# A change to a kernel

A Trainium2 kernel in raw Bass. Each change is traced through the code before it is run; then its result is given, and at the end why.

## The inputs

From the reference program:

~~~python
D_MODEL = 2048
BATCH = 1
SEQ = 256
DEPTH = 1
MLA_HEADS = 8
MLA_Q_RANK = 512
MLA_KV_RANK = 256
MLA_NOPE_DIM = 128
MLA_ROPE_DIM = 64
MLA_V_DIM = 128
MLA_QK_DIM = MLA_NOPE_DIM + MLA_ROPE_DIM
MLA_Q_BLOCK = 128
MOBA_HEADS = 8
MOBA_HEAD_DIM = 128
MOBA_BLOCK = 256
MOBA_TOPK = 3
MOBA_Q_CHUNK = 32
MLA_WIDTH = MLA_HEADS * MLA_V_DIM
MOBA_WIDTH = MOBA_HEADS * MOBA_HEAD_DIM
MIX_WIDTH = MLA_WIDTH + MOBA_WIDTH
IN_SPLITS = (MLA_Q_RANK, MLA_KV_RANK, MLA_ROPE_DIM, MOBA_WIDTH, MOBA_WIDTH, MOBA_WIDTH)
IN_PROJ_DIM = sum(IN_SPLITS)
FFN_DIM = 5632
ROPE_THETA = 10000.0
NORM_EPS = 1e-6
NEG_INF = -1e30
kernel_name = "hymba_mla_moba_macaron_block"
_drawn_inputs = setup_inputs
def setup_inputs(seed: int = 0) -> dict:
    key = jax.random.key(seed)
    ks = jax.random.split(key, 24)
    def w(k, fan_in, fan_out):
        return jax.random.normal(k, (DEPTH, fan_in, fan_out), jnp.float32) * fan_in ** -0.5
    def g(k, n):
        return 1.0 + 0.02 * jax.random.normal(k, (DEPTH, n), jnp.float32)
    return {
        "x": jax.random.normal(ks[0], (BATCH, SEQ, D_MODEL), jnp.float32),
        "ffn1_pre_g": g(ks[1], D_MODEL),
        "ffn1_w_gate": w(ks[2], D_MODEL, FFN_DIM),
        "ffn1_w_up": w(ks[3], D_MODEL, FFN_DIM),
        "ffn1_w_down": w(ks[4], FFN_DIM, D_MODEL),
        "ffn1_post_g": g(ks[5], D_MODEL),
        "mix_pre_g": g(ks[6], D_MODEL),
        "w_in": w(ks[7], D_MODEL, IN_PROJ_DIM),
        "mla_q_norm_g": g(ks[8], MLA_Q_RANK),
        "mla_kv_norm_g": g(ks[9], MLA_KV_RANK),
        "mla_w_uq": w(ks[10], MLA_Q_RANK, MLA_HEADS * MLA_QK_DIM),
        "mla_w_ukv": w(ks[11], MLA_KV_RANK, MLA_HEADS * (MLA_NOPE_DIM + MLA_V_DIM)),
        "mla_out_g": g(ks[12], MLA_WIDTH),
        "moba_out_g": g(ks[13], MOBA_WIDTH),
        "w_out": w(ks[14], MIX_WIDTH, D_MODEL),
        "mix_post_g": g(ks[15], D_MODEL),
        "ffn2_pre_g": g(ks[16], D_MODEL),
        "ffn2_w_gate": w(ks[17], D_MODEL, FFN_DIM),
        "ffn2_w_up": w(ks[18], D_MODEL, FFN_DIM),
        "ffn2_w_down": w(ks[19], FFN_DIM, D_MODEL),
        "ffn2_post_g": g(ks[20], D_MODEL),
    }
def setup_inputs(seed=0):
    import zlib
    import numpy as np
    out = dict(_drawn_inputs(seed))
    spreads = {}
    factors = {'ffn1_pre_g': 3.056,
     'ffn1_post_g': 4.423,
     'mla_q_norm_g': 6.387,
     'mla_kv_norm_g': 4.056,
     'mla_out_g': 22.667,
     'moba_out_g': 21.73,
     'mix_post_g': 10.629,
     'ffn2_pre_g': 19.875,
     'ffn2_post_g': 35.069}
    for name, (base, spread) in spreads.items():
        noise = np.random.default_rng([zlib.crc32(name.encode()), seed]).standard_normal(out[name].shape)
        drawn = base * np.exp(spread * noise) if base else spread * noise
        out[name] = __import__('jax').numpy.asarray(drawn.astype(out[name].dtype))
    for name, factor in factors.items():
        out[name] = (out[name] * factor).astype(out[name].dtype)
    return out
~~~

## The kernel

This version passes the check below. Parts that the changes do not touch are left out, as marked.

~~~python
from collections import namedtuple
from contextlib import ExitStack
import numpy as np
import concourse.bass as bass
from concourse import mybir
P = 128
TILES = 2
TOKENS = P * TILES
D = 2048
DC = D // P
FFN = 5632
FB = 256
N_FB = FFN // FB
FC = FFN // P
HEADS = 8
HD = 128
ROPE = 64
Q_RANK, KV_RANK = 512, 256
QC, KVC = Q_RANK // P, KV_RANK // P
BANK = 512
RAW = 4
PIECE = 2048
WARM = 20
SCRATCH = 1024
# ... lines 25 to 31 stand in the diff
EPS = 1e-6
MASKED = -1e30
MOBA_SCALE = float(HD) ** -0.5
MLA_SCALE = float(HD + ROPE) ** -0.5
IN_BLOCKS, UQ_BLOCKS, UKV_BLOCKS, OUT_BLOCKS = 8, 4, 4, 4
LAT = KV_RANK + ROPE
UQ_WIDTH = 2 * (HD + ROPE)
GU1 = 0
DOWN1 = GU1 + 4 * N_FB
DP = 32
IN = DOWN1 + DP
UQ = IN + 4 * IN_BLOCKS
UKV = UQ + UQ_BLOCKS
OUT = UKV + UKV_BLOCKS
GU2 = OUT + 4 * OUT_BLOCKS
DOWN2 = GU2 + 4 * N_FB
PIECES = DOWN2 + DP
HALF = DP // 2
B_GU1 = 0
B_IN = B_GU1 + N_FB
B_UQ = B_IN + IN_BLOCKS
B_UKV = B_UQ + UQ_BLOCKS
B_OUT = B_UKV + UKV_BLOCKS
B_GU2 = B_OUT
T_GU1 = 0
T_CQ = T_GU1 + N_FB
T_CKV = T_CQ + 1
T_QK = T_CKV + 1
T_UQ = T_QK + 4
T_UKV = T_UQ + UQ_BLOCKS
# ... lines 62 to 76 left out
def fills_before(first):
    return first // RAW - (2 * UNITS + 1 + DP // RAW) * (first >= IN)
def piece(first, i=0, step=0):
    return Piece(first + step * i, first % RAW, fills_before(first) + (step // RAW) * i, first % 2)
Unit = namedtuple("Unit", "u even")
FIRST, SECOND, LAST, TAIL = (Unit(n, n % 2 == 0) for n in (1, 2, UNITS, UNITS + 1))
LOOPS = (UNITS - 3) // 2
def unit_at(i, k):
    return Unit(i * 2 + (k + 3), k == 1)
def unit_behind(v):
    return Unit(v.u + 1, not v.even)
def down_chunks(n):
    return 2 * D_CHUNKS + 2 * (n % HALF)
L_A, L_B, L_C, L_D = range(PLAIN)
PLAIN_ROW = {L_D: 0, L_A: 1, L_B: 2, L_C: 3}
O_P3, O_P1, O_P7, O_P6, O_P2, O_P5, O_P4 = range(5, 12)
B_0, B_1, B_2, B_3 = range(12, 16)
MADE = {L_A: -1, O_P6: 0, L_B: 1, L_C: 2, O_P2: 3, O_P5: 4, L_D: 5, O_P4: 6}
USED = {L_A: 0, O_P6: 1, L_B: 2, O_P2: 3, L_C: 4, O_P5: 5, O_P4: 6, L_D: 7}
MADE_FIRST = {B_0: 0, O_P6: 1, B_1: 2, B_2: 3, O_P2: 4, O_P5: 5, B_3: 6, O_P4: 7, L_D: 8}
USED_FIRST = {B_0: 0, O_P6: 1, B_1: 2, O_P2: 3, B_2: 4, O_P5: 5, B_3: 6, O_P4: 7, L_D: 8}
MADE_TAIL = {L_A: -1, L_B: 0, L_C: 1}
USED_TAIL = {L_A: 0, L_B: 1, L_C: 2}
OP_COUNT = {O_P3: 1, O_P1: 2, O_P7: 3}
OP_TURN = {O_P3: 1, O_P1: 0, O_P7: 1, O_P6: 0, O_P2: 1, O_P5: 0, O_P4: 1}
A11, A21, A12, A22 = range(4)
S1, S2, S3, S4 = range(4)
FAR_BANK, X_BANK = 0, 5
R11, R12, R21, R22 = range(4)
D_ORDER = (O_P1, O_P3, O_P2, O_P7, O_P5, O_P6, O_P4)
D_GROUPS = 4
D_STEPS = len(D_ORDER) * D_GROUPS
D_HALF = D_STEPS // 2
# ... lines 110 to 116 stand in the diff
    ctx = ExitStack()
    with ctx:
        def sb(name, shape, dt=F32, stack=ctx):
            return stack.enter_context(nc.sbuf_tensor(name, shape, dt))
        def sem(name):
            return ctx.enter_context(nc.semaphore(name))
        sb("align_pad", [P, ALIGN_PAD // 4])
        with ExitStack() as s:
            normed = sb("normed", [P, PAIRS, 4, P], F32, s)
# ... lines 126 to 137 stand in the diff
            act_hi = sb("act_hi", [P, DC, TOKENS], F32R, s)
            act_lo = sb("act_lo", [P, DC, TOKENS], F32R, s)
        with ExitStack() as s:
            side_hi = sb("side_hi", [P, D_CHUNKS, TOKENS], F32R, s)
            side_lo = sb("side_lo", [P, D_CHUNKS, TOKENS], F32R, s)
            sums_hi = sb("sums_hi", [P, 4, D_PAIRS, P], F32R, s)
            sums_lo = sb("sums_lo", [P, 4, D_PAIRS, P], F32R, s)
            sums_late = sb("sums_late", [P, 4, D_PAIRS, P], F32, s)
        q2T = sb("q2T", [P, HEADS, TOKENS])
        k2T = sb("k2T", [P, HEADS, TOKENS])
        q2pT = sb("q2pT", [P, HEADS // 2, TOKENS])
        sb("q2p_pad", [P, HEADS // 2, TOKENS])
        v2 = sb("v2", [P, TILES, HEADS * HD])
        with ExitStack() as s:
            hidT = sb("hidT", [P, FC, TOKENS], F32, s)
        with ExitStack() as s:
            sb("first_hid", [P, 4, TOKENS], F32, s)
            ahead = sb("ahead", [P, RAW, PIECE], F32, s)
            a11_hi = sb("a11_hi", [P, PAIRS, P], F32R, s)
            a11_lo = sb("a11_lo", [P, PAIRS, P], F32R, s)
            kept7 = sb("kept7", [P, BANK], F32, s)
        with ExitStack() as s:
            mix_hi = sb("mix_hi", [P, DC // 2, TOKENS], F32R, s)
            mix_lo = sb("mix_lo", [P, DC // 2, TOKENS], F32R, s)
        qkT = sb("qkT", [P, 2 * HEADS, TOKENS])
        v1 = sb("v1", [P, TILES, HEADS * HD])
        heads = sb("heads", [P, TILES, D])
        k2pT = sb("k2pT", [P, 2, TOKENS])
        tab_q = sb("tab_q", [P, TILES, MLA_TAB])
        sb("hid_pad", [P, 320])
        with ExitStack() as s:
            hid_split = sb("hid_split", [P, 2, 2, 2, TOKENS], F32R, s)
        with ExitStack() as s:
            op_hi1 = sb("op_hi1", [P, OPERAND], F32R, s)
            silu = sb("silu", [P, TILES, FB], F32, s)
        with ExitStack() as s:
            sb("junk_at", [P, 2, 2, 2, TOKENS], F32, s)
            junk = sb("junk", [P, D], BF16, s)
        lat_hi = sb("lat_hi", [P, QC + KVC, TOKENS], F32R)
        lat_lo = sb("lat_lo", [P, QC + KVC, TOKENS], F32R)
        with ExitStack() as s:
            xT = sb("xT", [P, DC, TOKENS], F32, s)
        with ExitStack() as s:
            pair_hi = sb("pair_hi", [P, PAIRS, 4, P], F32R, s)
            pair_lo = sb("pair_lo", [P, PAIRS, 4, P], F32R, s)
            op_hi0 = sb("op_hi0", [P, OPERAND], F32R, s)
        op_hi = (op_hi0, op_hi1)
        with ExitStack() as s:
            sums_early = sb("sums_early", [P, 4, D_PAIRS, P], F32, s)
        with ExitStack() as s:
            scaled = sb("scaled", [P, TILES, D], F32, s)
        with ExitStack() as s:
            lat = sb("lat", [P, TILES, Q_RANK + KV_RANK + ROPE], F32, s)
        masked = sb("masked", [P, 2, 3 * P])
        probsT = sb("probsT", [P, 2, 3 * P])
        sb("lat_pad", [P, 128])
        turn_in = sb("turn_in", [P, TILES, BANK])
        rot_a = sb("rot_a", [P, BANK])
        rot_b = sb("rot_b", [P, BANK])
        tab_r = sb("tab_r", [P, TILES, MOBA_TAB])
        gain_row = sb("gain_row", [P, D])
        tab = sb("tab", [P, TILES, MOBA_TAB + MLA_TAB])
        with ExitStack() as s:
            end_parts = sb("end_parts", [P, 2, BANK], F32, s)
        probs = sb("probs", [P, 2, 3 * P])
        sb("probs_pad", [P, 192])
        with ExitStack() as s:
            hid = sb("hid", [P, TILES, FB], F32, s)
        sb("end_pad", [P, 64])
        sumsq = sb("sumsq", [P, TILES, 4])
        var = sb("var", [P, 10, TILES])
        peak = sb("peak", [P, 2, TILES])
        shift = sb("shift", [P, 2, TILES])
        total = sb("total", [P, 2, TILES])
        rtotal = sb("rtotal", [P, 2, TILES])
        sb("hid_rest", [P, TILES * FB - 128])
        ident = sb("ident", [P, P])
        mask = sb("mask", [P, 2 * P])
        gain = sb("gain", [P, G_ROWS])
# ... lines 217 to 224 stand in the diff
        rows_landed = [sem(f"rows_landed{t}") for t in range(TILES)]
        gains_landed = sem("gains_landed")
        tab_landed = sem("tab_landed")
        rows_spilled = sem("rows_spilled")
        gain_row_landed = sem("gain_row_landed")
        raw_landed = [sem(f"raw_landed{s}") for s in range(RAW)]
        stored = sem("stored")
        zeroed = sem("zeroed")
        consts_made = sem("consts_made")
        mask_cleared = sem("mask_cleared")
        hi_ready = sem("hi_ready")
        lo_ready = sem("lo_ready")
        mix_hi_half = sem("mix_hi_half")
        mix_lo_half = sem("mix_lo_half")
        hid_hi_ready = sem("hid_hi_ready")
        piece_used = sem("piece_used")
        tile0_done = sem("tile0_done")
        rows_ready = sem("rows_ready")
        quad_turned = sem("quad_turned")
        act_hi_ready = sem("act_hi_ready")
        act_ready = sem("act_ready")
        squared = sem("squared")
        var_ready = sem("var_ready")
        rs_ready = sem("rs_ready")
        silu_ready = sem("silu_ready")
        taken = sem("taken")
        turned = sem("turned")
        kept = sem("kept")
        tab_scaled = sem("tab_scaled")
        rot_step = sem("rot_step")
# ... lines 255 to 267 left out
        sum4_landed = sem("sum4_landed")
# ... lines 269 to 271 left out
        ahead_landed = [sem(f"ahead_landed{n}") for n in range(RAW)]
# ... lines 273 to 316 left out
        def turn_at(turn, k, j):
            bank = ((0, 6, 4, 6) if turn == 2 else (6, 4, 6, 4))[k] + j // 2
            return banks[:, bank, (j % 2) * TOKENS:(j % 2 + 1) * TOKENS]
# ... lines 320 to 327 left out
        def down_quad(q):
            at = DOWN_QUAD_AT[q] * D_OPERAND
            return raw[:, :, :].rearrange("p s n -> p (s n)")[:, at:at + D_OPERAND]\
                .rearrange("p (a n) -> p a n", a=D_PAIRS)
        def op_split_at(k):
            return op_split[:, k, :].rearrange("p (a n) -> p a n", a=D_PAIRS)
# ... lines 334 to 337 left out
        def quad_row(stage, v, q):
            return v.u * 4 + (4 * (ffn(stage) * UNITS - 1) + q)
        def pair_act(op, a):
            if op == O_P1:
                return a11_hi[:, a, :], a11_lo[:, a, :]
            if op in (O_P2, O_P4):
                t = 0 if op == O_P2 else 1
                return act_hi[:, 2 * a + 1, tile_of(t)], act_lo[:, 2 * a + 1, tile_of(t)]
            n = {O_P5: S1, O_P6: S2, O_P7: S3, O_P3: S4}[op]
            return pair_hi[:, a, n, :], pair_lo[:, a, n, :]
        def near_bank(v):
            return 2 if v.even else 6
        def op_slot(v, op):
            return (OP_TURN[op] + v.even) % 2
        def op_bank(v, op):
            if op in (O_P3, O_P2):
                return near_bank(v)
            if op in (O_P7, O_P4):
                return near_bank(v) + 1
            return X_BANK
        def made(stage, v, k):
            if v is FIRST:
                return stage + 13 + MADE_FIRST[k]
            return v.u * 8 + (stage + 7 + (MADE_TAIL if v is TAIL else MADE)[k])
        def used(stage, v, k):
            if v is FIRST:
                return stage + 13 + USED_FIRST[k]
            return v.u * 8 + (stage + 6 + (USED_TAIL if v is TAIL else USED)[k])
        def plain_turn(k):
            return {L_D: 0, L_A: 1, L_B: 0, L_C: 1}[k]
# ... lines 368 to 374 stand in the diff
        def near_block(v):
            return v.u * 2 + 2
        def far_block(v):
            return v.u * 2 + 3
        def unit_before(v):
            return Unit(v.u - 1, not v.even)
        def ffn(stage):
            return 0 if stage == GU1 else 1
        def per_unit(stage, u, count, n):
            return u * count + (ffn(stage) * count * UNITS - count + n)
        def down(stage):
            return 0 if stage == DOWN1 else 1
        def down_piece_of(stage, n):
            return Piece(stage + n, (4, 3)[n % 2], plain_fills(GU1 if stage == DOWN1 else GU2, TAIL, L_C) + n // 2,
                         n % 2)
        def down_group(n):
            return n // len(D_ORDER)
        def down_step(stage, n):
            return D_STEPS * down(stage) + n + 1
        def down_sum(stage, group, k):
            return 4 * (D_GROUPS * down(stage) + group) + k
        def side(stage, group, k):
            return 3 * (D_GROUPS * down(stage) + group) + k + 1
        def quad_loads(stage, group):
            return 16 * (QUAD_LOADS * down(stage) + UNITS + 1 + group)
        def down_bank(n):
            half, op = n // D_HALF, D_ORDER[n % len(D_ORDER)]
            if op == O_P2:
                return down_banks(half, 0)
            if op == O_P3:
# ... lines 405 to 433 left out
        def _(sp):
            def raw_free(pc):
                if not (isinstance(pc.index, int) and pc.index < RAW):
                    sp.wait_ge(lo_ready, pc.index - RAW + 1)
            def load(pc, width=PIECE):
                raw_free(pc)
                sp.dma_start(raw[:, pc.slot, 0:width], stream[bass.ds(pc.index, 1), :, 0:width]
                             .rearrange("o p n -> (o p) n")).then_inc(raw_landed[pc.slot], 16)
            def load_from(first, end):
                with sp.Fori(0, (end - first) // RAW) as i:
                    for n in range(RAW):
                        load(piece(first + n, i, RAW))
            def load_plain(stage, v, k):
                owner = v if k == L_D else unit_before(v)
                row = owner.u * PLAIN + (stage + 4 * DENSE - PLAIN + PLAIN_ROW[k])
                sp.dma_start(plain_raw(k), stream[bass.ds(row, 1), :, 0:PLAIN_WIDTH]
                             .rearrange("o p (c n) -> (o p) c n", c=PLAIN_CHUNKS))\
# ... lines 451 to 457 left out
            def load_unit(stage, v):
                behind = unit_behind(v)
                sp.wait_ge(op_lo_ready, per_unit(stage, v.u, 3, OP_COUNT[O_P7]))
                load_quad(stage, behind, R22)
# ... lines 462 to 467 left out
                load_quad(stage, behind, R21)
                sp.wait_ge(lo_ready, made(stage, v, O_P5))
                load_quad(stage, behind, R12)
                if v is FIRST:
                    sp.wait_ge(lo_ready, made(stage, v, O_P4))
                    load_quad(stage, behind, R11)
# ... lines 474 to 477 left out
                else:
# ... lines 479 to 481 left out
                    load_quad(stage, behind, R11)
                sp.wait_ge(lo_ready, made(stage, behind, L_A))
                load_plain(stage, behind, L_C)
            def load_units(stage):
# ... lines 486 to 490 left out
                for n, q in enumerate((R22, R11, R12, R21)):
                    sp.wait_ge(lo_ready, stage + 9 + n)
                    load_quad(stage, FIRST, q)
                    if n < RAW - 1:
# ... lines 495 to 506 left out
                load_down_quad(down_stage, 0, R11)
                load_down_quad(down_stage, 0, R22)
# ... lines 509 to 511 left out
                load_down_quad(down_stage, 0, R12)
                load_down_quad(down_stage, 0, R21)
# ... lines 514 to 519 left out
            def load_down(stage, n):
                pc = down_piece_of(stage, n)
                sp.dma_start(raw[:, pc.slot, :], stream[pc.index, :, :]).then_inc(plain_landed[pc.split], 16)
            def load_down_quad(stage, group, q):
                row = 8 * UNITS + 4 * (D_GROUPS * down(stage) + group) + q
                sp.dma_start(down_quad(q), paired[row, :, 0:D_OPERAND].rearrange("p (a n) -> p a n", a=D_PAIRS))\
# ... lines 526 to 529 left out
            def load_down_stage(stage, gain_row_use):
# ... lines 531 to 535 left out
                for n in range(1, D_STEPS):
# ... lines 537 to 551 left out
                    if op == O_P7 and not last:
                        sp.wait_ge(down_sum_ready, down_sum(stage, group, 3))
                        load_down_quad(stage, group + 1, R22)
                    elif op == O_P5 and not last:
                        sp.wait_ge(down_lo_ready, down_step(stage, n))
                        load_down_quad(stage, group + 1, R12)
                    elif op == O_P6 and not last:
                        sp.wait_ge(down_sum_ready, down_sum(stage, group, 4))
                        sp.wait_ge(down_lo_ready, down_step(stage, n))
                        load_down_quad(stage, group + 1, R11)
                    elif op == O_P4 and not last:
                        sp.wait_ge(down_lo_ready, down_step(stage, n))
                        load_down_quad(stage, group + 1, R21)
            def load_mix_first():
                sp.wait_ge(down_lo_ready, D_STEPS)
                for n in range(RAW):
                    if n == RAW - 1:
                        sp.wait_ge(lo_ready, IN)
                    pc = piece(IN + n)
                    sp.dma_start(raw[:, pc.slot, :], stream[pc.index, :, :]).then_inc(raw_landed[pc.slot], 16)
# ... lines 572 to 577 left out
            sp.dma_start(raw[:, 0, 0:PIECE // 2], stream[0, :, 0:PIECE // 2]).then_inc(first_landed, 16)
            for n in range(RAW):
# ... lines 580 to 582 left out
                if n == 0:
                    sp.dma_start(raw[:, 0, PIECE // 2:], stream[0, :, PIECE // 2:]).then_inc(raw_landed[0], 16)
            load(piece(RAW))
            for t in range(TILES):
                sp.dma_start(rows[:, t, :], x_dram[:, t, :]).then_inc(rows_landed[t], 16)
            for n in range(RAW + 1, 3 * RAW):
# ... lines 589 to 601 left out
            load_from(OUT, GU2 + 3 * RAW)
# ... lines 603 to 610 left out
        def _(pool):
# ... lines 612 to 625 left out
            def inverse_rms(job, parts, width, factor, col=0):
                c = factor ** -2
                for n in range(parts):
                    for t in range(TILES):
# ... lines 630 to 632 left out
                        if n == 0:
                            step(nc.gpsimd.tensor_scalar(var[:, job, one], sumsq[:, one, col], c / width, c * EPS,
                                                         ALU.mult, ALU.add))
                        else:
                            step(nc.gpsimd.tensor_scalar(var[:, job, one], sumsq[:, one, n], c / width,
                                                         var[:, job, one], ALU.mult, ALU.add))
# ... lines 639 to 641 left out
            def add_quads(stage, v):
                pool.wait_ge(sum_ready, per_unit(stage, v.u, 2, 1))
                nc.gpsimd.dma_start(quad_raw(R12), paired[bass.ds(quad_row(stage, v, R11), 1), :, :]
                                    .rearrange("o p n -> (o p) n"), accum_op=ALU.add,
                                    max_dma_last_dim=2 * OPERAND).then_inc(sum1_landed, 16)
                pool.wait_ge(lo_ready, made(stage, v, O_P6))
                nc.gpsimd.dma_start(quad_raw(R11), paired[bass.ds(quad_row(stage, v, R21), 1), :, :]
                                    .rearrange("o p n -> (o p) n"), accum_op=ALU.add,
# ... lines 650 to 677 left out
        def _(act):
            def take_high(pc, width=PIECE):
# ... lines 680 to 682 left out
                nc.scalar.activation(w_hi[:, pc.split, 0:width], raw[:, pc.slot, 0:width], ACT.Copy)\
                  .then_inc(hi_ready, 1)
            def turn_high(turn, k, chunks=range(4)):
# ... lines 686 to 689 left out
                for j in chunks:
                    c = 4 * k + j
                    nc.scalar.activation(act_split(turn, c)[0], turned_chunk(turn, c), ACT.Copy,
                                         scale=gain[:, DC * turn + c:DC * turn + c + 1]).then_inc(act_hi_ready, 1)
# ... lines 694 to 700 left out
            def gate(stage, b, parity):
# ... lines 702 to 704 left out
                for t in range(TILES):
                    nc.scalar.activation(silu[:, t, :], result(parity, t)[:, 0:FB], ACT.Silu,
                                         scale=rs[:, job, t:t + 1]).then_inc(silu_ready, 1)
            def plain_high(stage, v, k):
# ... lines 709 to 723 left out
                nc.scalar.activation(cut(w_hi, turn, PLAIN_CHUNKS, BANK), plain_raw(k), ACT.Copy).then_inc(hi_ready, 1)
            def ahead_high(stage, n):
                act.wait_ge(ahead_landed[n], 16 * (ffn(stage) + 1))
                act.wait_ge(piece_used, stage + 4 * (DENSE - 1) + n - 1 if n < 2 else used(stage, FIRST, B_0 + n - 2))
                nc.scalar.activation(w_hi[:, n % 2, :], ahead[:, n, :], ACT.Copy).then_inc(hi_ready, 1)
            def operand_high(stage, v, op, before=None):
                if op in (O_P3, O_P1, O_P2):
                    q = OP_RAW[op]
                    act.wait_ge(pair_landed[q], v.u * 16 + 16 * ffn(stage) * QUAD_LOADS)
                if op == O_P3 and before is not None:
                    act.wait_ge(piece_used, used(stage, before, O_P5))
                elif op == O_P1 and before is not None:
                    act.wait_ge(piece_used, used(stage, before, O_P4))
                elif op == O_P7:
                    act.wait_ge(sum_ready, per_unit(stage, v.u, 2, 1))
                    act.wait_ge(op_used, per_unit(stage, v.u, 3, OP_COUNT[O_P3]))
                elif op == O_P6:
                    act.wait_ge(sum_ready, per_unit(stage, v.u, 2, 2))
                    act.wait_ge(op_used, per_unit(stage, v.u, 3, OP_COUNT[O_P1]))
                elif op == O_P2:
                    act.wait_ge(op_used, per_unit(stage, v.u, 3, OP_COUNT[O_P7]))
                elif op == O_P5:
                    act.wait_ge(sum1_landed, per_unit(stage, v.u, 16, 16))
                    act.wait_ge(piece_used, used(stage, v, O_P6))
                elif op == O_P4:
                    act.wait_ge(sum4_landed, per_unit(stage, v.u, 16, 16))
                    act.wait_ge(piece_used, used(stage, v, O_P2))
                nc.scalar.activation(op_hi[op_slot(v, op)][:, :], op_raw(op), ACT.Copy)\
                  .then_inc(hi_ready if op in MADE else op_hi_ready, 1)
            def keep_p3(stage, v):
                if v is FIRST:
                    act.wait_ge(inv_ready, 2 * ffn(stage) + 2)
# ... lines 756 to 762 stand in the diff
                act.wait_ge(op_used, per_unit(stage, v.u, 3, OP_COUNT[O_P1]))
                nc.scalar.activation(banks[:, near_bank(v), :], banks[:, X_BANK, :], ACT.Copy, scale=inv[:, 0, 0:1])\
                  .then_inc(part_kept, 1)
            def keep_p7(stage, v):
                act.wait_ge(op_used, per_unit(stage, v.u, 3, OP_COUNT[O_P7]))
                nc.scalar.activation(kept7[:, :], banks[:, near_bank(v) + 1, :], ACT.Copy, scale=inv[:, 0, 1:2])\
                  .then_inc(part_kept, 1)
            def gate_at(stage, b, bank, done):
                first, job = (B_GU1, R_PRE1) if stage == GU1 else (B_GU2, R_PRE2)
                act.wait_ge(taken, b * 2 + 2 * first)
                act.wait_ge(piece_used, done)
                for t in range(TILES):
                    nc.scalar.activation(silu[:, t, :], banks[:, bank + t, 0:FB], ACT.Silu,
                                         scale=rs[:, job, t:t + 1]).then_inc(silu_ready, 1)
            def gate_near(stage, v, at):
                gate_at(stage, near_block(v), near_bank(v), used(stage, at, L_A))
            def gate_far(stage, v, at):
                gate_at(stage, far_block(v), FAR_BANK, used(stage, at, L_C))
            def first_unit(stage):
                v = FIRST
                keep_p3(stage, v)
                operand_high(stage, v, O_P7)
                keep_hidden(stage, 2)
                begin_near(stage, v)
                operand_high(stage, v, O_P6)
                ahead_high(stage, 1)
                ahead_high(stage, 2)
                keep_p7(stage, v)
                operand_high(stage, v, O_P2)
# ... lines 792 to 826 left out
            def gate_up(stage, turn):
                if turn == 0:
                    for j in range(4):
# ... lines 830 to 833 left out
                        nc.scalar.activation(w_hi[:, 0, quarter(j)], raw[:, 0, quarter(j)], ACT.Copy)\
# ... lines 835 to 839 left out
                    for half in range(2):
                        cols = slice(half * PIECE // 2, (half + 1) * PIECE // 2)
                        nc.scalar.activation(w_hi[:, 1, cols], raw[:, 1, cols], ACT.Copy)\
# ... lines 843 to 889 left out
            def take_high_down(pc):
                act.wait_ge(plain_landed[pc.split], 16 * (pc.fills + 1))
                act.wait_ge(piece_used, pc.index - 1)
                nc.scalar.activation(w_hi[:, pc.split, :], raw[:, pc.slot, :], ACT.Copy).then_inc(hi_ready, 1)
# ... lines 894 to 897 left out
            def down_operand_high(gu_stage, stage, n):
# ... lines 899 to 907 left out
                nc.scalar.activation(op_split_at(0), down_raw(op), ACT.Copy).then_inc(down_hi_ready, 1)
# ... lines 909 to 933 left out
            def take_high_last(pc):
# ... lines 935 to 937 left out
                for j in range(2):
                    cols = slice(j * D // 2, (j + 1) * D // 2)
                    nc.scalar.activation(w_hi[:, pc.split, cols], raw[:, pc.slot, cols], ACT.Copy)                      .then_inc(last_hi_ready, 1)
# ... lines 941 to 989 left out
            def latent_high(first, chunks, bank, g):
                for c in range(chunks):
                    nc.scalar.activation(lat_hi[:, first + c, :],
                                         banks[:, bank + c // 2, (c % 2) * TOKENS:(c % 2 + 1) * TOKENS],
                                         ACT.Copy, scale=gain[:, g + c:g + c + 1]).then_inc(lat_hi_ready, 1)
# ... lines 995 to 1043 left out
            def take_high_half(pc, half, first_half=None):
                cols = slice(half * PIECE // 2, (half + 1) * PIECE // 2)
# ... lines 1046 to 1048 left out
                ins = nc.scalar.activation(w_hi[:, pc.split, cols], raw[:, pc.slot, cols], ACT.Copy)
# ... lines 1050 to 1072 left out
            def exponentials(u):
                a = u % 2
                scale = MOBA_SCALE if u < HEADS else MLA_SCALE
# ... lines 1076 to 1079 left out
                nc.scalar.activation(probs[:, a, 0:P], masked[:, a, 0:P], ACT.Exp, bias=shift[:, a, 0:1],
                                     scale=scale, accum_out=total[:, a, 0:1])
                nc.scalar.activation(probs[:, a, P:], masked[:, a, P:], ACT.Exp, bias=shift[:, a, 1:2],
                                     scale=scale, accum_out=total[:, a, 1:2]).then_inc(probs_ready, 1)
# ... lines 1084 to 1146 left out
        def _(dve):
            def take_low(pc, width=PIECE):
                dve.wait_ge(hi_ready, pc.index + 1)
                nc.vector.tensor_tensor(w_lo[:, pc.split, 0:width], raw[:, pc.slot, 0:width],
# ... lines 1151 to 1170 left out
            def plain_low(stage, v, k):
                turn = plain_turn(k)
                dve.wait_ge(hi_ready, made(stage, v, k))
                nc.vector.tensor_tensor(cut(w_lo, turn, PLAIN_CHUNKS, BANK), plain_raw(k),
                                        cut(w_hi, turn, PLAIN_CHUNKS, BANK), ALU.subtract).then_inc(lo_ready, 1)
            def ahead_low(stage, n):
                dve.wait_ge(hi_ready, made(stage, FIRST, B_0 + n))
                nc.vector.tensor_tensor(w_lo[:, n % 2, :], ahead[:, n, :], w_hi[:, n % 2, :], ALU.subtract)\
                  .then_inc(lo_ready, 1)
            def operand_low(stage, v, op):
                if op in MADE:
                    dve.wait_ge(hi_ready, made(stage, v, op))
                else:
                    dve.wait_ge(op_hi_ready, per_unit(stage, v.u, 3, OP_COUNT[op]))
                slot = op_slot(v, op)
                nc.vector.tensor_tensor(op_lo[:, slot, :], op_raw(op), op_hi[slot][:, :], ALU.subtract)\
                  .then_inc(lo_ready if op in MADE else op_lo_ready, 1)
            def sum3(stage, v):
                dve.wait_ge(pair_landed[R12], v.u * 16 + 16 * ffn(stage) * QUAD_LOADS)
                nc.vector.tensor_tensor(quad_raw(R22), quad_raw(R22), quad_raw(R12), ALU.add).then_inc(sum_ready, 1)
            def sum2(stage, v):
                dve.wait_ge(sum_ready, per_unit(stage, v.u, 2, 1))
                nc.vector.tensor_tensor(quad_raw(R11), quad_raw(R11), quad_raw(R22), ALU.add).then_inc(sum_ready, 1)
            def begin_bank(bank, t, negative, kept_part, op):
                nc.vector.scalar_tensor_tensor(
                    out=banks[:, bank, :], in0=banks[:, X_BANK, :], scalar=inv[:, negative, t:t + 1], in1=kept_part,
                    op0=ALU.mult, op1=op).then_inc(banks_added, 1)
            def begin_near(stage, v):
                dve.wait_ge(part_kept, per_unit(stage, v.u, 3, 3))
                dve.wait_ge(piece_used, used(stage, v, O_P6))
                begin_bank(near_bank(v) + 1, 1, 0, kept7[:, :], ALU.add)
            def begin_far(stage, v):
# ... lines 1203 to 1209 stand in the diff
                sum2(stage, v)
                operand_low(stage, v, O_P7)
                operand_low(stage, v, O_P6)
                ahead_low(stage, 1)
                ahead_low(stage, 2)
                operand_low(stage, v, O_P2)
                begin_near(stage, v)
                operand_low(stage, v, O_P5)
                ahead_low(stage, 3)
                operand_low(stage, v, O_P4)
                plain_low(stage, v, L_D)
                begin_far(stage, v)
                multiply_hidden(stage, DENSE - 1, 2)
                operand_low(stage, SECOND, O_P3)
                plain_low(stage, SECOND, L_A)
                operand_low(stage, SECOND, O_P1)
                sum3(stage, SECOND)
            def unit(stage, v, last=False):
                behind, before = unit_behind(v), FIRST if v is SECOND else unit_before(v)
                sum2(stage, v)
                operand_low(stage, v, O_P7)
                operand_low(stage, v, O_P6)
                plain_low(stage, v, L_B)
                multiply_hidden(stage, near_block(before), near_bank(before))
                plain_low(stage, v, L_C)
                operand_low(stage, v, O_P2)
                begin_near(stage, v)
                operand_low(stage, v, O_P5)
                plain_low(stage, v, L_D)
                operand_low(stage, v, O_P4)
                multiply_hidden(stage, far_block(before), FAR_BANK)
# ... lines 1241 to 1246 left out
            def spread_rs(stage):
                job = R_PRE1 if stage == GU1 else R_PRE2
                for t in range(TILES):
                    ins = nc.vector.tensor_scalar(rs_rows[:, t, :], ident[:, :], 0.0, rs[:, job, t:t + 1],
                                                  ALU.mult, ALU.add)
                ins.then_inc(rs_spread, 1)
                nc.vector.reciprocal(inv[:, 0, :], rs[:, job, :]).then_inc(inv_ready, 1)
                dve.wait_ge(inv_ready, 2 * ffn(stage) + 1)
                nc.vector.tensor_scalar(inv[:, 1, :], inv[:, 0, :], -1.0, None, ALU.mult).then_inc(inv_ready, 1)
            def join_split(stage):
                dve.wait_ge(act_ready, (0 if stage == GU1 else 3 * DC) + W_CHUNKS)
                nc.vector.tensor_tensor(normed[:, :, :, :].rearrange("p a o n -> p (a o n)"),
                                        act_hi[:, 0:W_CHUNKS, :].rearrange("p c n -> p (c n)"),
                                        act_lo[:, 0:W_CHUNKS, :].rearrange("p c n -> p (c n)"), ALU.add)\
                  .then_inc(norm_step, 1)
            def norm_pairs(stage):
                dve.wait_ge(rs_turned, ffn(stage) + 1)
                dve.wait_ge(norm_step, 5 * ffn(stage) + 1)
                for a in range(PAIRS):
                    both = normed[:, a, :, :].rearrange("p (k t) n -> p k (t n)", k=2)
                    row = banks[:, X_BANK, 0:TOKENS].unsqueeze(1).to_broadcast([P, 2, TOKENS])
                    ins = nc.vector.tensor_tensor(both, both, row, ALU.mult)
                ins.then_inc(norm_step, 1)
            def sum_pairs(stage):
# ... lines 1271 to 1283 left out
                nc.vector.tensor_tensor(sum_at(S4), at(A12), sum_at(S2), ALU.add).then_inc(norm_step, 1)
# ... lines 1285 to 1292 left out
            def add_residual(job, turn, scale_last, following=None):
                def add(k, t):
# ... lines 1295 to 1299 left out
                    nc.vector.scalar_tensor_tensor(
                        out=rows[:, t, quarter(k)], in0=scaled[:, t, quarter(k)], scalar=rs[:, job, t:t + 1],
                        in1=rows[:, t, quarter(k)], op0=ALU.mult, op1=ALU.add).then_inc(rows_ready, 1)
                for k in range(4):
                    for t in range(TILES):
                        add(k, t)
# ... lines 1306 to 1314 left out
            def take_low_last(pc):
# ... lines 1316 to 1318 left out
                for j in range(2):
                    cols = slice(j * D // 2, (j + 1) * D // 2)
                    dve.wait_ge(last_hi_ready, j + 1)
                    nc.vector.tensor_tensor(w_lo[:, pc.split, cols], raw[:, pc.slot, cols], w_hi[:, pc.split, cols],
                                            ALU.subtract).then_inc(last_lo_ready, 1)
            def finish():
                def add_part(t, n):
# ... lines 1326 to 1328 left out
                    nc.vector.tensor_scalar(var[:, R_POST2, t:t + 1], sumsq[:, t, 1 + n:2 + n], 4.0 / D,
                                            var[:, R_POST2, t:t + 1], ALU.mult, ALU.add).then_inc(last_var_ready, 1)
                    nc.vector.tensor_tensor(scaled[:, t, quarter(2 + n)], banks[:, down_banks(1, t) + n, :],
                                            gain_row[:, quarter(2 + n)], ALU.mult).then_inc(y_scaled, 1)
                def add(t, k):
                    nc.vector.scalar_tensor_tensor(
                        out=rows[:, t, quarter(k)], in0=scaled[:, t, quarter(k)], scalar=rs[:, R_POST2, t:t + 1],
                        in1=rows[:, t, quarter(k)], op0=ALU.mult, op1=ALU.add).then_inc(rows_ready, 1)
                dve.wait_ge(var_ready, VAR_STEPS)
                for t in range(TILES):
# ... lines 1339 to 1343 left out
                    for k in range(4):
                        add(t, k)
            def gate_up(stage):
# ... lines 1347 to 1380 left out
                multiply_hidden(stage, near_block(LAST), near_bank(LAST))
                plain_low(stage, TAIL, L_C)
            def take_low_down(pc):
                dve.wait_ge(hi_ready, pc.index + 1)
                nc.vector.tensor_tensor(w_lo[:, pc.split, :], raw[:, pc.slot, :], w_hi[:, pc.split, :],
# ... lines 1386 to 1399 left out
            def down_sum3(stage, group):
                dve.wait_ge(pair_landed[R12], quad_loads(stage, group))
                nc.vector.tensor_tensor(down_quad(R22), down_quad(R22), down_quad(R12), ALU.subtract)\
                  .then_inc(down_sum_ready, 1)
            def down_sum1():
                nc.vector.tensor_tensor(down_quad(R12), down_quad(R12), down_quad(R11), ALU.subtract)\
                  .then_inc(down_sum_ready, 1)
            def down_sum2(stage, group):
                dve.wait_ge(down_sum_ready, down_sum(stage, group, 1))
                nc.vector.tensor_tensor(down_quad(R11), down_quad(R11), down_quad(R22), ALU.add)\
                  .then_inc(down_sum_ready, 1)
            def down_sum4(stage, group):
                dve.wait_ge(down_sum_ready, down_sum(stage, group, 3))
                nc.vector.tensor_tensor(down_quad(R21), down_quad(R21), down_quad(R11), ALU.subtract)\
                  .then_inc(down_sum_ready, 1)
            def sum_sides(stage, group):
# ... lines 1416 to 1418 left out
                nc.vector.tensor_tensor(to[:, S1, :, :], hid_at[:, :, 0, 1, :], hid_at[:, :, 1, 1, :], ALU.add)\
# ... lines 1420 to 1435 left out
            def end_sum(stage, half, to, bank_of, other, step):
                dve.wait_ge(end_step, 4 * (2 * down(stage) + half) + step)
                n = D_HALF * half + D_ORDER.index(bank_of)
                nc.vector.tensor_tensor(end_part(to), banks[:, down_bank(n), :], end_part(other), ALU.add)\
                  .then_inc(end_step, 1)
            def end_add(bank, k):
                nc.vector.tensor_tensor(banks[:, bank, :], banks[:, bank, :], end_part(k), ALU.add).then_inc(end_added, 1)
# ... lines 1443 to 1471 left out
            def down_proj(gu_stage, stage, sums_before, gain_loads):
# ... lines 1473 to 1476 left out
                multiply_hidden(gu_stage, N_FB - 1, FAR_BANK)
# ... lines 1478 to 1544 left out
            def rotate_done(a, b, to, count):
                dve.wait_ge(rot_step, count)
                return nc.vector.tensor_tensor(to, a, b, ALU.add)
# ... lines 1548 to 1562 left out
            def latent_low(first, chunks, bank, g):
                for c in range(chunks):
                    if c % 2 == 0:
                        dve.wait_ge(lat_hi_ready, first + c + 2)
                    nc.vector.scalar_tensor_tensor(
                        out=lat_lo[:, first + c, :],
                        in0=banks[:, bank + c // 2, (c % 2) * TOKENS:(c % 2 + 1) * TOKENS],
# ... lines 1570 to 1576 left out
            def mix_in():
# ... lines 1578 to 1590 left out
                for t in range(TILES):
# ... lines 1592 to 1600 left out
                    nc.vector.tensor_tensor(again, a, b, ALU.add).then_inc(pe_rows, 1)
# ... lines 1602 to 1667 left out
            def mask_scores(u):
                a = u % 2
                scale = MOBA_SCALE if u < HEADS else MLA_SCALE
# ... lines 1671 to 1674 left out
                nc.vector.tensor_tensor_reduce(
                    out=masked[:, a, 0:P], in0=s[:, 0:P], in1=mask[:, P:], scale=1.0, scalar=3 * MASKED,
                    op0=ALU.add, op1=ALU.max, accum_out=peak[:, a, 0:1])
                nc.vector.tensor_tensor_reduce(
                    out=masked[:, a, P:], in0=s[:, P:3 * P], in1=mask[:, :], scale=1.0, scalar=3 * MASKED,
                    op0=ALU.add, op1=ALU.max, accum_out=peak[:, a, 1:2]).then_inc(peaked, 1)
                dve.wait_ge(peaked, u + 1)
                nc.vector.tensor_scalar(shift[:, a, :], peak[:, a, :], -scale, None, ALU.mult)\
# ... lines 1683 to 1697 left out
            def take_low_half(pc, half, first_half=None):
                cols = slice(half * PIECE // 2, (half + 1) * PIECE // 2)
# ... lines 1700 to 1703 left out
                ins = nc.vector.tensor_tensor(w_lo[:, pc.split, cols], raw[:, pc.slot, cols],
# ... lines 1705 to 1757 left out
            for j in range(4):
# ... lines 1759 to 1762 left out
                nc.vector.tensor_tensor(w_lo[:, 0, quarter(j)], raw[:, 0, quarter(j)], w_hi[:, 0, quarter(j)],
                                        ALU.subtract).then_inc(chunk_lo_ready if j < 3 else lo_ready, 1)
                turn_low(0, 0, (j,))
            for half in range(2):
                cols = slice(half * PIECE // 2, (half + 1) * PIECE // 2)
# ... lines 1768 to 1771 left out
                nc.vector.tensor_tensor(w_lo[:, 1, cols], raw[:, 1, cols], w_hi[:, 1, cols],
# ... lines 1773 to 1791 left out
        def _(pe):
# ... lines 1793 to 1852 left out
            def plain_product(stage, v, k, owner):
                turn = plain_turn(k)
                pe.wait_ge(lo_ready, made(stage, v, k))
                bank = FAR_BANK if k in (L_B, L_C) else near_bank(owner)
                chunk = W_CHUNKS if k in (L_D, L_B) else W_CHUNKS + PLAIN_CHUNKS
                rhs_hi, rhs_lo = cut(w_hi, turn, PLAIN_CHUNKS, BANK), cut(w_lo, turn, PLAIN_CHUNKS, BANK)
                for j in range(PLAIN_CHUNKS):
                    c = chunk + j
                    for t in range(TILES):
                        mm = three_passes(banks[:, bank + t, :], act_hi[:, c, tile_of(t)], act_lo[:, c, tile_of(t)],
                                          rhs_hi[:, j, :], rhs_lo[:, j, :], start=False,
                                          stop=k in (L_A, L_C) and j == PLAIN_CHUNKS - 1, chain=True)
# ... lines 1865 to 1876 left out
            def product(stage, v, op):
# ... lines 1878 to 1894 left out
                for a in range(PAIRS):
                    hi, lo = pair_act(op, a)
                    mm = three_passes(banks[:, bank, :], hi, lo, op_hi[slot][:, quarter(a)],
                                      op_lo[:, slot, quarter(a)], start=fresh and a == 0, stop=a == PAIRS - 1,
# ... lines 1899 to 1932 left out
            def turn_rs(stage):
                pe.wait_ge(rs_spread, ffn(stage) + 1)
                for t in range(TILES):
                    mm = nc.tensor.matmul(banks[:, X_BANK, tile_of(t)], rs_rows[:, t, :], ident[:, :],
                                          start=True, stop=True)
                mm.then_inc(rs_turned, 1)
            def turn_hidden(stage, b):
# ... lines 1940 to 1943 left out
                for c in range(2):
                    for t in range(TILES):
                        mm = nc.tensor.transpose(banks[:, 4, c * TOKENS + t * P:c * TOKENS + (t + 1) * P],
# ... lines 1947 to 1992 left out
            def down_product(gu_stage, stage, n):
# ... lines 1994 to 2002 left out
                for a in range(D_PAIRS):
# ... lines 2004 to 2049 left out
            def turn_latent(first, chunks, bank, col, count):
                pe.wait_ge(taken, count)
                for c in range(chunks):
                    for t in range(TILES):
                        mm = nc.tensor.transpose(banks[:, bank + c // 2, (c % 2) * TOKENS + t * P:
                                                       (c % 2) * TOKENS + (t + 1) * P],
# ... lines 2056 to 2064 left out
            def mix_in():
# ... lines 2066 to 2071 left out
                for i in range(4):
                    dense_piece(piece(IN + 8 + i), i, B_IN + 2, 0)
                    if i == 1:
                        turn_latent(QC, KVC, 6, Q_RANK, 2 * B_IN + 4)
                        pe.wait_ge(pe_rows, 2)
                        for v in range(2):
                            for t in range(TILES):
                                at = v * TOKENS + t * P
# ... lines 2080 to 2233 left out
def rope_tables():
    parts = []
    for dim in (HD, ROPE):
        inv = (np.float32(1.0) / (np.float32(10000.0) ** (np.arange(0, dim, 2, dtype=np.float32) / np.float32(dim))))
        ang = np.arange(TOKENS, dtype=np.float32)[:, None] * inv.astype(np.float32)[None, :]
        parts += [np.cos(ang), -np.sin(ang), np.sin(ang)]
    return np.concatenate(parts, axis=1).astype(np.float32)
def lay_out_weights(w):
    stream = np.zeros((PIECES, P, PIECE), np.float32)
# ... lines 2243 to 2250 left out
    for n, gu, dn in ((1, GU1, DOWN1), (2, GU2, DOWN2)):
# ... lines 2252 to 2258 left out
        for half in range(2):
# ... lines 2260 to 2262 left out
            for g in range(D_GROUPS // 2):
                row = 8 * UNITS + 4 * (D_GROUPS * (n - 1) + D_GROUPS // 2 * half + g)
                paired[row:row + 4, :, 0:D_OPERAND] = [side_by_side([w_down[D_CHUNKS * g + 2 * a + k, :, 2 * half + b]
                                                                     for a in range(D_PAIRS)])
                                                       for k in range(2) for b in range(2)]
        for u in range(1, UNITS + 1):
            near, far = blocks[DENSE + 2 * (u - 1)], blocks[DENSE + 2 * (u - 1) + 1]
            row, mid = gu + 4 * DENSE + PLAIN * (u - 1), W_CHUNKS + PLAIN_CHUNKS
            stream[row:row + PLAIN, :, 0:PLAIN_WIDTH] = [side_by_side(b[c:c + PLAIN_CHUNKS])
                                                         for b in (near, far) for c in (W_CHUNKS, mid)]
            row = 4 * ((n - 1) * UNITS + u - 1)
            paired[row:row + 4] = [side_by_side([b[2 * a + k] for a in range(PAIRS)])
# ... lines 2275 to 2285 left out
def kernel(**inputs):
# ... lines 2287 to 2293 left out
    arrays = {
        "x": x,
        "x_turned": np.ascontiguousarray(x[0].reshape(TOKENS, DC, P).transpose(2, 1, 0)),
# ... lines 2297 to 2304 left out
    args.append(nc.dram_tensor("out_rows", (1, TOKENS, D), F32, kind="ExternalOutput").ap())
# ... lines 2306 to 2308 left out
~~~

## The check

Each version is built for the chip and then run in the instruction-level simulator with its race detector on. The run must end, and the outputs must be finite and agree with the reference within bounds. A version can fail by a data race, a semaphore race, a deadlock, NaN or inf, wrong values, a read of memory that it has not written, or a refusal by the build. The simulator fills memory that was never written with NaN and refuses most reads of bytes that still belong to an earlier tile. The race detector takes semaphore waits and drains, with what follows from them, as order. Queue order serves between TensorE's matmuls and transposes, except in the row-tile case below; on another engine it does not order a compute instruction's write after an earlier compute instruction's read, whatever the distance. It also counts as data races, when nothing orders them, two engines on one PSUM bank and 32-partition quadrant, reads included; two matmuls from different row tiles of one tiling mode into one bank and quadrant; and two Pool instructions in which different Q7 cores both read or both write the same 16 partitions, the cores being counted from each operand's start partition. A wait on an engine's compute instruction covers its earlier compute instructions. Most reads of SBUF or PSUM bytes last written under another tensor's name are refused, padding included.

## Change 1, to the kernel above

~~~diff
--- before.py
+++ after.py
@@ -25,7 +25,7 @@
 ALIGN_PAD = 896
 DENSE = 4
 UNITS = (N_FB - DENSE) // 2
-PAIRS, D_PAIRS = 5, 3
+PAIRS, D_PAIRS = 4, 3
 W_CHUNKS, D_CHUNKS = 2 * PAIRS, 2 * D_PAIRS
 PLAIN_CHUNKS = (DC - W_CHUNKS) // 2
 OPERAND, D_OPERAND, PLAIN_WIDTH = PAIRS * BANK, D_PAIRS * BANK, PLAIN_CHUNKS * BANK
@@ -110,7 +110,7 @@
 QUAD_LOADS = UNITS + D_GROUPS
 SIDE_A11, SIDE_SUMS, SIDE_REST = range(3)
 QUAD_AT = {R22: 0, R11: 1, R12: 2, R21: 3}
-DOWN_QUAD_AT = {R12: 0, R21: 1, R11: 2, R22: 3}
+DOWN_QUAD_AT = {R22: 0, R12: 1, R21: 2, R11: 3}
 OP_RAW = {O_P1: R11, O_P3: R22, O_P7: R22, O_P6: R11, O_P5: R12, O_P2: R21, O_P4: R11}
 DOWN_RAW = {O_P1: R11, O_P3: R22, O_P7: R22, O_P6: R11, O_P5: R12, O_P2: R21, O_P4: R21}
 def build_layer(nc, x, xT_in, stream, paired, gains, post_gains, rope, out):
@@ -126,12 +126,13 @@
             normed_sum = sb("normed_sum", [P, PAIRS, 4, P], F32, s)
         with ExitStack() as s:
             op_lo = sb("op_lo", [P, 2, OPERAND], F32R, s)
+            kept3 = sb("kept3", [P, BANK], F32, s)
+            plain_late = sb("plain_late", [P, PLAIN_CHUNKS, BANK], F32, s)
+            sb("quads_pad", [P, BANK], F32, s)
             quads = sb("quads", [P, 4, OPERAND], F32, s)
         op_split = sb("op_split", [P, 2, D_OPERAND], F32R)
         rows = sb("rows", [P, TILES, D])
         raw = sb("raw", [P, RAW + 1, PIECE])
-        with ExitStack() as s:
-            w_tail = sb("w_tail", [P, 4, PIECE], F32, s)
         w_hi = sb("w_hi", [P, 2, PIECE], F32R)
         w_lo = sb("w_lo", [P, 2, PIECE], F32R)
         with ExitStack() as s:
@@ -217,8 +218,7 @@
         rs = sb("rs", [P, 10, TILES])
         minus_half = sb("minus_half", [P, TILES])
         inv = sb("inv", [P, 2, TILES])
-        kept3 = raw[:, RAW, PLAIN_WIDTH:]
-        rs_rows = raw[:, RAW, PLAIN_WIDTH:PLAIN_WIDTH + TOKENS].rearrange("p (t n) -> p t n", t=TILES)
+        rs_rows = raw[:, RAW, 0:TOKENS].rearrange("p (t n) -> p t n", t=TILES)
         junk_mix = probs[:, 0, 0:256].bitcast(BF16)
         banks = ctx.enter_context(nc.psum_tensor("banks", [P, 8, BANK], F32))
         xT_landed = [sem(f"xT_landed{k}") for k in range(4)]
@@ -368,7 +368,7 @@
         def plain_raw(k):
             if plain_turn(k) == 0:
                 return raw[:, RAW, 0:PLAIN_WIDTH].rearrange("p (c n) -> p c n", c=PLAIN_CHUNKS)
-            return w_tail[:, 0:PLAIN_CHUNKS, PLAIN_WIDTH:]
+            return plain_late[:, :, :]
         def plain_fills(stage, v, k):
             before = 0 if stage == GU1 else 2 * UNITS + DP // 2
             return v.u * 2 + (before + {L_D: -1, L_B: -2, L_A: -3, L_C: -2}[k])
@@ -756,7 +756,7 @@
                 else:
                     act.wait_ge(banks_added, per_unit(stage, v.u - 1, 3, 3))
                 act.wait_ge(op_used, per_unit(stage, v.u, 3, OP_COUNT[O_P3]))
-                nc.scalar.activation(kept3, banks[:, near_bank(v), :], ACT.Copy, scale=inv[:, 0, 0:1])\
+                nc.scalar.activation(kept3[:, :], banks[:, near_bank(v), :], ACT.Copy, scale=inv[:, 0, 0:1])\
                   .then_inc(part_kept, 1)
             def begin_near(stage, v):
                 act.wait_ge(part_kept, per_unit(stage, v.u, 3, 1))
@@ -1203,7 +1203,7 @@
                 blocks = B_GU1 if stage == GU1 else B_GU2
                 dve.wait_ge(taken, 2 * blocks + 2 * DENSE - 2 if v is FIRST else v.u * 4 + (2 * blocks + 4))
                 dve.wait_ge(piece_used, used(stage, v, O_P5))
-                begin_bank(FAR_BANK, 0, 1, kept3, ALU.add)
+                begin_bank(FAR_BANK, 0, 1, kept3[:, :], ALU.add)
                 begin_bank(FAR_BANK + 1, 1, 1, kept7[:, :], ALU.subtract)
             def first_unit(stage):
                 v = FIRST
~~~

### Trace

1. The diff, hunk by hunk.
 - `PAIRS` goes from 5 to 4. This gives `W_CHUNKS` 10→8, `PLAIN_CHUNKS` 3→4, `OPERAND` 2560→2048 and `PLAIN_WIDTH` 1536→2048.
 - `DOWN_QUAD_AT` is permuted, which moves the four down quads inside `raw`.
 - `kept3`, `plain_late` and `quads_pad` join the scope of `op_lo` and `quads`; `w_tail` goes.
 - `kept3` is no longer a view of `raw`. `rs_rows` moves to columns 0:256 of `raw[:, RAW]`.
 - `plain_raw` with turn 1 (L_A, L_C) is now `plain_late`.
 - Two uses of `kept3` become `kept3[:, :]`.

2. Shapes. Products read chunks 0..7 in pairs. `plain_product` starts at 8 for L_D and L_B and at 12 for L_A and L_C, four chunks each, so it ends at 15. The layout uses `mid = W_CHUNKS + PLAIN_CHUNKS` = 12, which agrees. `paired` rows hold 4 × 512 = 2048 and `D_OPERAND` 1536 still fits. `quarter(a)` for a = 0..3 spans an operand exactly. `plain_raw` turn 0 takes columns 0:2048 of slot 4, the whole slot. All 16 chunks are covered once.

3. Bytes of the changed scope, from the start of `op_lo`. Before: `op_lo` 0–20480, `quads` 20480–61440. After: `op_lo` 0–16384, `kept3` 16384–18432, `plain_late` 18432–26624, pad to 28672, `quads` 28672–61440. The total is unchanged, so space is not at stake. Overlaid names are `op_split` 0–12288, `rows` 12288–28672 and `raw` from 28672. Each new quad is therefore exactly one `raw` slot: R22 0, R11 1, R12 2, R21 3.

4. First quad loads: the loop waits `lo_ready >= stage + 9 + n` for R22, R11, R12, R21. Piece 8+n is the last raw piece in slot n, since pieces 12..15 go through `ahead`. The wait for n covers slot n, and the new quad n sits in slot n. This closes, more simply than before, when each quad straddled two slots.

5. Do the down quads collide with the last unit's quads? Offsets in `raw`: down R22 0–6144 lies on quad R22. Down R12 6144–12288 lies on R22 and R11. Down R21 12288–18432 lies on R11 and R12. Down R11 18432–24576 lies on R12. The issue order is R11, R22, then R12, R21. The first two need only quads R12 and R22 free; the later two need R11, whose last reader is O_P4. The old map needed quads R12 and R21 free first, then R22 and R11. The new needs fit the same two steps, given that `O_P7` and `sum2` finish with R22 early in the unit. The exact waits are left out.

6. Down pieces use slots 4 and 3. Slot 3 is quad R21, last read for O_P2; in the old layout slot 3 also lay in R21. Down quads end at 24576, the start of slot 3. No new overlap.

7. `kept3`. Its writer is ACT in `keep_p3`; its reader is DVE in `begin_far`. The rewrite for v waits `banks_added >= per_unit(stage, v.u - 1, 3, 3)`, the third add of the unit before. `begin_bank(FAR_BANK, 0, 1, kept3[:, :], ALU.add)` precedes the counted last add on DVE, so the read is covered. For the forward order, `begin_near` waits `part_kept` at count 3, after both kept copies, and `begin_far` follows it in DVE order. The operand is SBUF beside one PSUM input, which is legal.

8. `kept3` now lies on `rows`. At FIRST, the ACT write waits `inv_ready` and `op_used` for O_P3. That product needed `pair_landed` and `op_lo`, whose old upper half lay on the same bytes of `rows`. The old bytes therefore already had to be free of rows by a comparable point. The spill wait itself is left out.

9. `plain_late`. L_C is loaded after `sp.wait_ge(lo_ready, made(stage, behind, L_A))`, so DVE's read of L_A, and ACT's before it through `hi_ready`, are finished. L_A's loads are left out. Previously they wrote the tails of `w_hi` and `w_lo`, which full-width dense pieces used, so the first L_A load had to follow those pieces. Bytes are written under `plain_late` before each read.

10. `plain_late` against the reload of `rows`. TAIL reads `plain_late` for L_A and L_C; the last read is `plain_low(stage, TAIL, L_C)`. The old layout required only `op_lo` and quad R22 to be free before `rows` returned. A reload issued before TAIL's L_C would now race. Its place and wait are left out, perhaps near `load_down_stage`. Nothing printed shows a reload that early, so this stays open, with no fault found.

11. `rs_rows` at slot 4, columns 0:256, is now inside turn 0's `plain_raw`. DVE writes it in `spread_rs` and PE reads it in `turn_rs`. Could FIRST's L_D already be in flight? `made(FIRST, L_D)` is stage + 21, late; its load stands in left-out lines. SP passes stage + 9..12 for the quads. The relation between that load and `rs_turned` is not printed. If L_D loads after the ahead pieces have been consumed, `norm_pairs` and `sum_pairs` are past and no overlap remains. Again open.

12. Shrunken overlays. `a11_*` takes 36864–40960 of the `hidT` scope, chunks 36..39; `kept7` takes chunks 40 and 41. Block 20 = `near_block(LAST)` writes those in TAIL, after `begin_far(LAST)` on DVE precedes `multiply_hidden(stage, near_block(LAST), ...)`, through which the hidden turn must pass. Blocks 18 and 19 come within unit 9, after ACT's `begin_near` has waited `op_used` for O_P1 of unit 9. This closes as far as printed.

13. `op_hi0` now occupies 16384–24576 of its scope, exactly `gain_row`; formerly `pair_lo` and `op_hi0` both overlapped it. The last user was O_P5 or later in both layouts. `silu` moves to 8192–10240 behind `op_hi1`; `hid_split` ends at 8192, and `junk` at 8192–12288 overlapped the old place too. `normed` and `normed_sum` fill 0–16384, exactly `op_lo`.

14. Counts. `made`, `used` and `per_unit` do not contain `PAIRS`. `join_split` waits for `W_CHUNKS` = 8 act chunks, two full groups of four. Removing `w_tail` removes no increment.

15. Weighing. The printed lines close shapes, the quad and slot map, the down order and `kept3`. The layout fits to the byte: quads on raw slots, the down map permuted to suit. The riskiest new access is `plain_late` on `rows` at TAIL, next to `rs_rows` under L_D. For L_C's load over L_A's bytes of `plain_late`, `sp.wait_ge(lo_ready, made(stage, behind, L_A))` closes it. The reload order is unseen, and if it fails it is a data race. The forecast is a pass.

Verdict before the run: it passes the check (chance of passing: 70 in 100).

### Result

The version passed the check. It also gave the right result on a Trainium2 chip.

## Why change 1 passed

A near version failed with a data race:

~~~text
RaceCondition: Single-core race (core 0)
WRITE(raw) without proper synchronization with prior op WRITE(quads) that updates sum4_landed to 144, but this WRITE only waited on sum4_landed >= 128. Both are SDMA packets (numbered per (queue, engine) ring, over the whole run, in the order their producers registered them): prior is packets on SWDGE queue 0 (qPoolDynamic) engines 0,1,2,3,4,5,6,7,8,9,10,11,12,13,14,15 (#17 on engine 0); current is packets on HWDGE queue of SP (qSPDynamicHW) engines 0,1,2,3,4,5,6,7,8,9,10,11,12,13,14,15 (#93 on engine 0): different DMA queues, and nothing but a waited semaphore orders packets across queues. Re [cut]
[cut]
~~~

From that version to this one:

~~~diff
--- before.py
+++ after.py
@@ -111,5 +111,5 @@
 SIDE_A11, SIDE_SUMS, SIDE_REST = range(3)
 QUAD_AT = {R22: 0, R11: 1, R12: 2, R21: 3}
-DOWN_QUAD_AT = {R12: 0, R21: 1, R11: 2, R22: 3}
+DOWN_QUAD_AT = {R22: 0, R12: 1, R21: 2, R11: 3}
 OP_RAW = {O_P1: R11, O_P3: R22, O_P7: R22, O_P6: R11, O_P5: R12, O_P2: R21, O_P4: R11}
 DOWN_RAW = {O_P1: R11, O_P3: R22, O_P7: R22, O_P6: R11, O_P5: R12, O_P2: R21, O_P4: R21}
~~~

The easiest place to break was the handover of `raw` from the last unit's quads to the down stage's quads. In bytes from the start of `raw`, the new quads are R22 0–8192, R11 8192–16384, R12 16384–24576 and R21 24576–32768.

SP issues `load_down_quad(down_stage, 0, R11)` and then R22 first; R12 and R21 follow later. With `DOWN_QUAD_AT = {R22: 0, R12: 1, R21: 2, R11: 3}` the first two fill 18432–24576 and 0–6144. Both miss quad R11. The loads that touch quad R11, down R12 and R21, come in the later step.

The near version kept R11 at 2, bytes 12288–18432, over the upper half of quad R11. Its load was not ordered after the accumulating load into `quad_raw(R11)`: the message has a WRITE(raw) from SP after `sum4_landed >= 128` against a Pool DMA that raises it to 144. At 16 per unit and `UNITS` = 9, 144 is the last unit's. The message does not name the instructions, but the pass leaves down R11: down R21 lay on quad R11 in the near version too, and it still does in the version that passed.

With five pairs, quad R11 ended at 12288, exactly where down R11 began. The rule comes from the message, and the DMA page agrees: only a waited semaphore orders DMAs across queues.

The trace in hindsight. The forecast was right. Step 5 decided it: it mapped each down quad to the unit quads beneath it and matched them to the two load steps. It did not try the old map with the new sizes, which is the near version's race.

Step 4 is false in "when each quad straddled two slots": the old R22 had 8192 of its 10240 bytes before `raw` and 2048 in slot 0 alone.

Steps 5, 8, 10, 11, 12 and 13 lean on left-out waits or load order. The pass settles in the simulator the open doubts about `plain_late` on `rows` and `rs_rows` under L_D; neither is a fault there. Step 15 ranked `plain_late` as riskiest, but the near run failed at the down map.

To carry over. When a tile size change moves buffers that overlay another stage's buffers, recompute in bytes which old buffer each early load of the next stage covers, and check that the load waits for the last DMA into that buffer.
